# A change to a kernel

A Trainium2 kernel in raw Bass. Each change is traced through the code before it is run; then its result is given, and at the end why.

## The inputs

From the reference program:

~~~python
D_MODEL = 1024
BATCH = 1
SEQ = 1024
DEPTH = 1
MIX_WIDTH = D_MODEL
ATT_WIDTH = MIX_WIDTH // 2
RNN_WIDTH = MIX_WIDTH - ATT_WIDTH
N_ATT_HEADS = 4
ATT_HEAD_DIM = ATT_WIDTH // N_ATT_HEADS
QK_DIM = ATT_HEAD_DIM // 2
N_RNN_BLOCKS = 8
RNN_BLOCK = RNN_WIDTH // N_RNN_BLOCKS
CONV_WIDTH = 4
LRU_C = 8.0
N_GROUPS = 4
EXPERTS_PER_GROUP = 8
N_EXPERTS = N_GROUPS * EXPERTS_PER_GROUP
TOP_K = 2
EXPERT_FF = D_MODEL // 2
Q_BLOCK = 128
MOE_CHUNK = 128
NORM_EPS = 1e-6
HEAD_NORM_EPS = 1e-5
IN_COLS = 3 * ATT_WIDTH + 2 * RNN_WIDTH
kernel_name = 'hymba_diffattn_rglru_hiermoe'
_drawn_inputs = setup_inputs
def setup_inputs(seed: int = 0) -> dict:
    key = jax.random.key(seed)
    ks = jax.random.split(key, 24)
    f32 = jnp.float32
    nrm = lambda k, shape, scale: jax.random.normal(k, shape, f32) * scale
    u = jax.random.uniform(ks[12], (DEPTH, RNN_WIDTH), f32, 0.9, 0.999)
    sa = u ** (1.0 / LRU_C)
    return {
        'x': jax.random.normal(ks[0], (BATCH, SEQ, D_MODEL), f32),
        'mix_norm_w': 1.0 + nrm(ks[1], (DEPTH, D_MODEL), 0.02),
        'w_in': nrm(ks[2], (DEPTH, D_MODEL, IN_COLS), D_MODEL ** -0.5),
        'lambda_q1': nrm(ks[3], (DEPTH, QK_DIM), 0.1),
        'lambda_k1': nrm(ks[4], (DEPTH, QK_DIM), 0.1),
        'lambda_q2': nrm(ks[5], (DEPTH, QK_DIM), 0.1),
        'lambda_k2': nrm(ks[6], (DEPTH, QK_DIM), 0.1),
        'head_norm_w': 1.0 + nrm(ks[7], (DEPTH, ATT_HEAD_DIM), 0.02),
        'conv_w': nrm(ks[8], (DEPTH, CONV_WIDTH, RNN_WIDTH), CONV_WIDTH ** -0.5),
        'conv_b': nrm(ks[9], (DEPTH, RNN_WIDTH), 0.01),
        'w_rgate': nrm(ks[10], (DEPTH, N_RNN_BLOCKS, RNN_BLOCK, RNN_BLOCK), RNN_BLOCK ** -0.5),
        'b_rgate': nrm(ks[11], (DEPTH, RNN_WIDTH), 0.01),
        'w_igate': nrm(ks[13], (DEPTH, N_RNN_BLOCKS, RNN_BLOCK, RNN_BLOCK), RNN_BLOCK ** -0.5),
        'b_igate': nrm(ks[14], (DEPTH, RNN_WIDTH), 0.01),
        'lru_lambda': jnp.log(sa) - jnp.log1p(-sa),
        'w_out': nrm(ks[15], (DEPTH, MIX_WIDTH, D_MODEL), MIX_WIDTH ** -0.5),
        'ffn_norm_w': 1.0 + nrm(ks[16], (DEPTH, D_MODEL), 0.02),
        'w_router_group': nrm(ks[17], (DEPTH, D_MODEL, N_GROUPS), D_MODEL ** -0.5),
        'b_router_group': nrm(ks[18], (DEPTH, N_GROUPS), 0.01),
        'w_router_expert': nrm(ks[19], (DEPTH, D_MODEL, N_EXPERTS), D_MODEL ** -0.5),
        'b_router_expert': nrm(ks[20], (DEPTH, N_EXPERTS), 0.01),
        'w_exp_gate': nrm(ks[21], (DEPTH, N_EXPERTS, D_MODEL, EXPERT_FF), D_MODEL ** -0.5),
        'w_exp_up': nrm(ks[22], (DEPTH, N_EXPERTS, D_MODEL, EXPERT_FF), D_MODEL ** -0.5),
        'w_exp_down': nrm(ks[23], (DEPTH, N_EXPERTS, EXPERT_FF, D_MODEL), EXPERT_FF ** -0.5),
        'final_norm_w': 1.0 + nrm(jax.random.fold_in(key, 99), (D_MODEL,), 0.02),
    }
def setup_inputs(seed=0):
    import zlib
    import numpy as np
    out = dict(_drawn_inputs(seed))
    spreads = {}
    factors = {'lambda_q2': 35.024,
     'b_rgate': 35.199,
     'b_igate': 33.283,
     'b_router_group': 3.235,
     'b_router_expert': 4.45,
     'final_norm_w': 8.156}
    for name, (base, spread) in spreads.items():
        noise = np.random.default_rng([zlib.crc32(name.encode()), seed]).standard_normal(out[name].shape)
        drawn = base * np.exp(spread * noise) if base else spread * noise
        out[name] = __import__('jax').numpy.asarray(drawn.astype(out[name].dtype))
    for name, factor in factors.items():
        out[name] = (out[name] * factor).astype(out[name].dtype)
    return out
~~~

## The kernel

This version passes the check below. Parts that the changes do not touch are left out, as marked.

~~~python
from contextlib import ExitStack
import concourse.bass as bass
from concourse import mybir
P = 128
F32 = mybir.dt.float32
F32R = mybir.dt.float32r
I32 = mybir.dt.int32
U32 = mybir.dt.uint32
ALU = mybir.AluOpType
ACT = mybir.ActivationFunctionType
AX = mybir.AxisListType
SEQ = 1024
D = 1024
KT = D // P
TT = SEQ // P
HALF = 512
HEADS = 4
DH = 128
QK = 64
CT = 4
# ... lines 21 to 41 left out
        self.sem, self.count = sem, 0
def span(start, n):
    return slice(start, start + n) if isinstance(start, int) else bass.ds(start, n)
def split_products(pe, out, lh, ll, rh, rl, start, stop):
# ... lines 46 to 50 left out
    for o, h in zip(out, range(len(out))):
        last = nc_mm(o, ll, rh[h], start=False, stop=stop)
# ... lines 53 to 58 stand in the diff
ROW_WIDTH = [(TT - s) * P for s in range(TT)]
def score_products(pe, ps_s, q_of, k_of, s):
    qt = slice((TT - 1 - s) * P, (TT - s) * P)
    for lo in range(0, ROW_WIDTH[s], HALF):
        cols = slice(lo, min(lo + HALF, ROW_WIDTH[s]))
# ... lines 64 to 69 left out
def project_and_recur(nc, io, persist):
    mixT, qkvT, ident = persist["mixT"], persist["qkvT"], persist["ident"]
    with ExitStack() as ctx:
        sb = lambda name, shape, dt=F32: ctx.enter_context(nc.sbuf_tensor(name, shape, dt))
        sem = lambda name: ctx.enter_context(nc.semaphore(name))
        hT_hi = sb("hT_hi", [P, KT, SEQ], F32R)
        hT_lo = sb("hT_lo", [P, KT, SEQ], F32R)
        persist["hT"] = hT_hi, hT_lo
        raw_at = persist["raw_at"] = nc.sbuf_base
        w_raw = sb("w_raw", [P, 2, KT, 2 * P])
# ... lines 80 to 82 left out
        v_nat = persist["v_nat"]
        w_hi, w_lo = (parts[:, 1].rearrange("p c (k n) -> p c k n", n=P) for parts in (k_parts, q_parts))
        tmp_at = nc.sbuf_base
        tmp = [scratch[:, n] for scratch in persist["scratch"] for n in range(2)] + [sb("tmp", [P, SEQ])]
# ... lines 87 to 89 left out
        raw_here, high_here, low_here = (persist[n] for n in ("raw_here", "high_here", "low_here"))
        neg_max, row_sum, inv_sum, coef, lam_v, lam_in = (persist[n] for n in ("neg_max", "row_sum", "inv_sum", "coef", "lam", "lam_in"))
        gate_w = sb("gate_w", [P, CT, 2, P])
        gate_cur = sb("gate_cur", [P, 2, P])
# ... lines 94 to 115 stand in the diff
        chan_t = sem("chan_t")
        chan_ready = sem("chan_ready")
# ... lines 118 to 124 stand in the diff
        w_free = sem("w_free")
        w_hi_ready = sem("w_hi_ready")
        w_lo_ready = sem("w_lo_ready")
        proj_done = sem("proj_done")
        proj_out = sem("proj_out")
        cur_ready = sem("cur_ready")
        conv_ready = sem("conv_ready")
        gates_done = sem("gates_done")
        gates_read = sem("gates_read")
# ... lines 134 to 137 left out
        lru_done = sem("lru_done")
# ... lines 139 to 145 left out
        persist["project_sems"] = range(rows_in.num, first_exp.num + 1)
        block = ctx.enter_context(nc.Block("project"))
# ... lines 148 to 172 stand in the diff
            for c in range(2):
                sp.dma_start(w_raw[:, 0, :, c * P:(c + 1) * P], w_cols[:, :, c * HALF:c * HALF + P]).then_inc(w_in[0], 16)
# ... lines 175 to 180 stand in the diff
        def _(pool):
            pool.memset(ident[:, :], 0.0).then_inc(ident0, 1)
            pool.memset(eps[:, :], NORM_EPS).then_inc(ident0, 1)
            pool.memset(gate_w[:, :, :, :], 0.0).then_inc(ident0, 1)
            pool.wait_ge(ident0, 3)
            pool.affine_select(out=ident[:, :], in_=ident[:, :], compare_op=ALU.not_equal, fill=1.0, base=0,
                               pattern=[[-1, P]], channel_multiplier=1).then_inc(consts, 1)
            for g, src in enumerate((io["w_rgate"], io["w_igate"])):
                for b in range(2):
                    half = slice(64 * b, 64 * b + 64)
# ... lines 191 to 199 stand in the diff
            pool.wait_ge(bias_own, 1)
            pool.affine_select(out=bias8[:, :], in_=bias8[:, :], compare_op=ALU.is_ge, fill=-BIG,
                               base=SEQ - P, pattern=[[-1, SEQ]], channel_multiplier=1).then_inc(bias_own, 1)
            pool.wait_ge(bias_own, 2)
            pool.tensor_scalar(bias8[:, :], bias8[:, :], 2.0 ** (-8.0 / HEADS), 1.0,
                               ALU.mult, ALU.mult).then_inc(persist["bias_ready"], 1)
# ... lines 206 to 224 stand in the diff
                act.wait_ge(proj_done, n[0] + 1)
                act.activation(w_hi[:, c % 2], w_raw[:, c // 2, :, (c % 2) * P:(c % 2 + 1) * P],
                               ACT.Copy).then_inc(w_hi_ready, 1)
            def evacuate(n, dst, c):
                act.wait_ge(proj_done, n + 3)
                act.activation(dst, ps[c % 2][:, :, :].rearrange("p a n -> p (a n)"), ACT.Copy).then_inc(proj_out, 1)
            def gates(t):
                act.wait_ge(gates_done, t + 2)
                act.wait_ge(lru_done, t + 1)
                link(act.activation(r_sb[:, :], ps_t[0][:, :, :].rearrange("p a n -> p (a n)"), ACT.Sigmoid,
                                    bias=chan[:, t + 20:t + 21]))
                act.activation(i_sb[:, :], ps_t[1][:, :, :].rearrange("p a n -> p (a n)"), ACT.Sigmoid,
                               bias=chan[:, t + 24:t + 25]).then_inc(gates_read, 1)
                act.activation(t_sb[:, :], r_sb[:, :], ACT.Tanh, scale=soft[:, 6, t:t + 1]).then_inc(tanh_ready, 1)
# ... lines 239 to 254 stand in the diff
            for tile in range(10):
                if 0 < tile < 9:
                    split_high((tile + 1, 64 if tile == 7 else 16 * ((tile + 1) // 4 + 1)), (tile + 1) % 4)
                if tile == 9:
                    act.wait_ge(conv_ready, CT)
                    for half, side in V_PIECES:
                        act.wait_ge(w_in[side], 16 * (5 - 2 * side))
                        act.activation(wv_hi[:, side, half], w_raw[:, side, half], ACT.Copy).then_inc(w_hi_ready, 1)
                if tile > 2 and tile % 2 == 1:
                    gates(tile // 2 - 1)
# ... lines 265 to 274 stand in the diff
                    act.activation(lam_v[:, 2:4], lam_v[:, 0:2], ACT.Exp).then_inc(lam_exp, 1)
                if j == FIRST_AT:
                    act.wait_ge(raw_here, 16)
                    act.activation(ahead_first[0], ahead_raw, ACT.Copy).then_inc(high_here, 1)
                if FIRST_AT <= j < FIRST_AT + EARLY:
                    r = j - FIRST_AT
                    for c in range(2):
                        act.wait_ge(first_read, 2 * r + c + 1)
                        ins = act.activation(prob[:, r, c, 0:ROW_WIDTH[r]], prob[:, r, c, 0:ROW_WIDTH[r]], ACT.Exp,
                                             bias=neg_max[:, r, c:c + 1], scale=-1.0,
                                             accum_out=row_sum[:, r, c:c + 1])
                    ins.then_inc(first_exp, 1)
        @block.vector
        def _(dve):
# ... lines 289 to 307 stand in the diff
                                        w_hi[:, c % 2].bitcast(F32), ALU.subtract)
                ins.then_inc(w_lo_ready, 1)
                if c % 2 == 1:
# ... lines 311 to 317 stand in the diff
                for back in (1, 2, 3):
                    at = t + 4 * (3 - back)
                    link(dve.scalar_tensor_tensor(out=into[:, back:], in0=mixT[:, CT + t, 0:SEQ - back], scalar=chan[:, at:at + 1],
                                                  in1=into[:, back:], op0=ALU.mult, op1=ALU.add))
                dve.sem_inc(conv_ready, 1)
            def recur(t):
# ... lines 324 to 328 left out
                dve.wait_ge(sqrt_ready, t + 1)
                link(dve.tensor_tensor(i_sb[:, :], i_sb[:, :], t_sb[:, :], ALU.mult))
# ... lines 331 to 344 stand in the diff
            lam = chan[:, 28:32]
            link(dve.tensor_scalar(soft[:, 0, :], lam, -1.0, 0.0, ALU.mult, ALU.max))
            dve.scalar_tensor_tensor(out=soft[:, 1, :], in0=lam, scalar=-1.0, in1=lam, op0=ALU.mult,
# ... lines 348 to 370 left out
            for n, (half, side) in enumerate(V_PIECES):
                dve.wait_ge(w_hi_ready, 11 + n)
# ... lines 373 to 381 stand in the diff
            for n in range(2):
                dve.tensor_tensor_reduce(lam_in[:, 2 * n, :], lam_in[:, 2 * n, :], lam_in[:, 2 * n + 1, :], 1.0, 0.0,
                                         ALU.mult, ALU.add, lam_v[:, n:n + 1]).then_inc(lam_sums, 1)
            dve.wait_ge(lam_exp, 1)
            link(dve.tensor_tensor(lam_v[:, 4:5], lam_v[:, 3:4], lam_v[:, 2:3], ALU.subtract))
            link(dve.tensor_scalar(lam_v[:, 5:6], lam_v[:, 4:5], -LAM_INIT, None, ALU.add))
            dve.wait_ge(persist["bias_ready"], 1)
            for r in range(EARLY):
# ... lines 390 to 396 left out
                link(dve.reciprocal(inv_sum[:, r, :], row_sum[:, r, :]))
                link(dve.scalar_tensor_tensor(out=coef[:, r:r + 1], in0=row_sum[:, r, 0:1], scalar=lam_v[:, 5:6],
                                              in1=inv_sum[:, r, 1:2], op0=ALU.mult, op1=ALU.mult))
                dve.scalar_tensor_tensor(out=prob[:, r, 0, 0:w], in0=prob[:, r, 1, 0:w], scalar=coef[:, r:r + 1],
                                         in1=prob[:, r, 0, 0:w], op0=ALU.mult, op1=ALU.add)
            dve.wait_ge(high_here, 1)
# ... lines 403 to 431 stand in the diff
                pe.wait_ge(w_lo_ready, n)
                pe.wait_ge(proj_out, n)
                for k in range(KT):
                    last = split_products(pe, [ps[c % 2][:, h, :] for h in range(2)],
                                          w_hi[:, c % 2, k, :], w_lo[:, c % 2, k, :],
                                          [hT_hi[:, k, h * HALF:(h + 1) * HALF] for h in range(2)],
                                          [hT_lo[:, k, h * HALF:(h + 1) * HALF] for h in range(2)],
                                          k == 0, k == KT - 1)
                last.then_inc(proj_done, 1)
            def gates(t):
                pe.wait_ge(conv_ready, t + 1)
                pe.wait_ge(cur_ready, t + 1)
                pe.wait_ge(gates_read, t + 1)
                for g in range(2):
                    for h in range(2):
# ... lines 447 to 454 stand in the diff
                    gates((n - 3) // 2)
            for j in range(TT):
                out = ps[j % 2][:, (j // 2) % 2]
                pe.wait_ge(proj_out, 11 if j == 0 else max(12, 9 + j))
                for k in range(KT):
                    pe.wait_ge(w_lo_ready, 12 + 2 * (k // 4))
                    tokens = slice(j * P, j * P + P)
# ... lines 462 to 465 left out
                if FIRST_AT <= j < FIRST_AT + EARLY:
# ... lines 467 to 469 left out
                    score_products(pe, [bank[:, :, :].rearrange("p a n -> p (a n)") for bank in ps_t],
                                   lambda part, rows, cols: q_parts[rows, 0, part, cols],
                                   lambda part, rows, cols: k_parts[rows, 0, part, cols], j - FIRST_AT).then_inc(first_scores, 1)
AHEAD = 4 * (HEADS - 1)
def attend(nc, io, persist):
    mixT, qkvT, ident, head_ss = (persist[n] for n in ("mixT", "qkvT", "ident", "head_ss"))
    with ExitStack() as ctx:
        sb = lambda name, shape, dt=F32: ctx.enter_context(nc.sbuf_tensor(name, shape, dt))
        sem = lambda name: ctx.enter_context(nc.semaphore(name))
        q_parts, k_parts = persist["q_parts"], persist["k_parts"]
        v_nat = persist["v_nat"]
# ... lines 481 to 487 stand in the diff
        bias = [persist["bias8"][:, :], bias_odd[:, :]]
        wout_raw = persist["wout_raw"] = nc.alloc_sbuf_tensor_at("wout_raw", [P, KT, D], F32, offset=persist["wout_at"])
        neg_max, row_sum, inv_sum, coef, lam = (persist[n] for n in ("neg_max", "row_sum", "inv_sum", "coef", "lam"))
        ps_s = [ctx.enter_context(nc.psum_tensor(f"ps_s{c}", [P, SEQ], F32)) for c in range(2)]
        ps_t = ctx.enter_context(nc.psum_tensor("ps_t", [P, SEQ], F32))
        ps_o = ctx.enter_context(nc.psum_tensor("ps_o", [P, HALF], F32))
# ... lines 494 to 499 stand in the diff
        scores_read = sem("scores_read")
        exp_done = sem("exp_done")
        att_ready = sem("att_ready")
        turned = sem("turned")
# ... lines 504 to 509 left out
        w_cols = io["w_in"][0].rearrange("(k p) n -> p k n", p=P)
# ... lines 511 to 523 left out
            return None if not 0 <= head < HEADS else (h * TT + (s - k), head, e)
        def part_of(parts, buffer, part, rows=slice(0, P), cols=slice(0, SEQ)):
# ... lines 526 to 531 stand in the diff
        CHUNKS_AT = [0, 0] + [KT] * 4 + [KT // 2] * 16
        ends = [sum(CHUNKS_AT[:n + 1]) // KT - 1 if sum(CHUNKS_AT[:n + 1]) % KT == 0 else None for n in range(len(CHUNKS_AT))]
        LAST_AT = {n: g for n, g in enumerate(ends) if CHUNKS_AT[n]}
        SPLIT_AT = {2: 1, 4: 2, TT - 1: 3, TT + 4: 4, 2 * TT - 1: 5}
        @block.sync
        def _(sp):
            for f in range(2, AHEAD // 2):
                sp.wait_ge(low_here, f)
                sp.dma_start(ahead_raw, w_cols[:, :, ahead_cols(f)]).then_inc(raw_here, 16)
            sp.dma_start(persist["head_w"][:, :], io["head_norm_w"][0].partition_broadcast(P)).then_inc(persist["wout_in"], 16)
            sp.wait_ge(ahead_done, AHEAD)
            sp.dma_start(wout_raw[:, :, :], io["w_out"][0].rearrange("(k p) n -> p k n", p=P)).then_inc(persist["wout_in"], 16)
# ... lines 544 to 559 stand in the diff
                    act.activation(mixT[:, head + 4, tile_of[e] * P:tile_of[e] * P + P], ps_o[:, 0:DH], ACT.Copy,
                                   scale=inv_sum[:, e, 0:1]).then_inc(out_scaled, 1)
                if at := behind(h, s, 2):
                    n, head, e = at
                    act.wait_ge(turned, n + 1)
                    need(act, pv_done, n)
                    act.activation(attT[:, 0:width[e]], ps_t[:, 0:width[e]], ACT.Copy).then_inc(turned_out, 1)
                if at := behind(h, s, 0):
                    n, head, e = at
                    for c in range(2):
                        act.wait_ge(scores_read, 2 * n + c + 3)
                        ins = act.activation(prob[:, n % 3, c, 0:width[e]], prob[:, n % 3, c, 0:width[e]], ACT.Exp,
# ... lines 572 to 581 stand in the diff
                    act.activation(ahead_weight(f)[0], ahead_raw, ACT.Copy).then_inc(high_here, 1)
                if at := behind(h, s, 4):
                    n, head, e = at
                    act.wait_ge(out_scaled, n + 1)
                    need(act, out_squared, n - 1)
                    act.activation(junk[:, n % 2], mixT[:, head + 4, tile_of[e] * P:tile_of[e] * P + P], ACT.Square,
                                   accum_out=head_ss[:, span(head * TT + tile_of[e], 1)]).then_inc(out_squared, 1)
            act.sem_inc(exp_done, EARLY)
            pipeline(emit)
        @block.vector
        def _(dve):
            link = Link(dve, dve_own)
            dve.sem_inc(scores_read, 2 + 2 * EARLY)
            dve.sem_inc(att_ready, EARLY)
# ... lines 596 to 604 stand in the diff
                        dve.wait_ge(bias_ready, h + 1)
                    dve.wait_ge(scores_done, n + 1)
                    b = bias[head % 2][:, SEQ - width[e]:SEQ]
# ... lines 608 to 625 left out
        def _(pe):
            pe.sem_inc(scores_done, EARLY)
            chunks = [(g, k) for g in range(AHEAD) for k in range(KT)]
            def scores(h, s):
                if s == 0:
                    pe.wait_ge(ahead_out, 4 * h)
                pe.wait_ge(scores_read, 2 * (h * TT + s) + 2)
                own = h % 2
                mm = score_products(pe, ps_s, lambda part, rows, cols: part_of(q_parts, own, part, rows, cols),
                                    lambda part, rows, cols: part_of(k_parts, own, part, rows, cols), s)
                mm.then_inc(scores_done, 1)
            def project_ahead(g, k):
# ... lines 638 to 644 stand in the diff
                if k == KT - 1:
                    mm.then_inc(ahead_done, 1)
# ... lines 647 to 668 left out
def need(eng, sem, value):
    if not isinstance(value, int) or value > 0:
        eng.wait_ge(sem, value)
TILES = range(TT)
KB = 1024
# ... lines 674 to 677 left out
def mix_and_route(nc, io, persist, ctx):
    mixT, ident, head_ss, head_w = (persist[n] for n in ("mixT", "ident", "head_ss", "head_w"))
    entries, gates, extra, m = (persist[n] for n in ("entries", "gates", "extra", "main_sems"))
    hn_d, x2_d, qkvT = (persist[n] for n in ("hn_d", "x2_d", "qkvT"))
    sb = lambda name, shape, dt=F32: ctx.enter_context(nc.sbuf_tensor(name, shape, dt))
    sem = lambda name: ctx.enter_context(nc.semaphore(name))
# ... lines 684 to 688 left out
    stat = sb("stat3", [P, 3, TT])
    silu_first = sb("silu_first", [P, 1])
    eps = sb("eps3", [P, 2])
# ... lines 692 to 729 left out
    at = persist["moe_at"] = (nc.sbuf_base + 63) // 128 * 128 + 64
# ... lines 731 to 739 left out
    x_sb = here("x_sb", [P, 2, D], 84)
    x2_sb = here("x2_sb", [P, 2, D], 92)
    norm_w = here("ffn_w", [P, D], 100)
# ... lines 743 to 746 left out
    before = here("before", [P, NX, NE], 102)
# ... lines 748 to 753 left out
    x_in = [sem(f"x3_in{n}") for n in range(2)]
# ... lines 755 to 767 left out
    root_ready = sem("root3_ready")
# ... lines 769 to 803 left out
        for half in range(2):
# ... lines 805 to 843 left out
        link = Link(act, act_own)
# ... lines 845 to 887 left out
        link = Link(dve, dve_own)
# ... lines 889 to 1035 left out
        link(dve.scalar_tensor_tensor(out=diff[:, 0, :], in0=diff[:, 0, :], scalar=1.0 / SEQ, in1=swap[:, :], op0=ALU.mult, op1=ALU.mult))
# ... lines 1037 to 1039 left out
        link = Link(dve, list_own)
# ... lines 1041 to 1060 left out
        link = Link(dve, list_own)
# ... lines 1062 to 1066 left out
        link = Link(dve, list_own)
# ... lines 1068 to 1075 left out
        link(dve.scalar_tensor_tensor(out=slot_f[:, 0, 0:NX], in0=slot_f[:, 1, 0:NX], scalar=float(EPG), in1=slot_f[:, 0, 0:NX],
                                      op0=ALU.mult, op1=ALU.add))
# ... lines 1078 to 1166 left out
RING = 6
# ... lines 1168 to 1178 left out
        self.x_in = [sem(f"{tag}_x_in{p}") for p in range(buffers)]
        self.y_out = [sem(f"{tag}_y_out{p}") for p in range(buffers)]
        self.split_high = sem(f"{tag}_split_high")
        self.split_low = sem(f"{tag}_split_low")
# ... lines 1183 to 1197 left out
    for which, name in enumerate(("w_exp_gate", "w_exp_up")):
# ... lines 1199 to 1206 left out
    ident, extra, tail = persist["ident"], persist["extra"], persist["tail"]
# ... lines 1208 to 1210 left out
    at = persist["moe_at"]
    here = lambda name, shape, kb, dt=F32: nc.alloc_sbuf_tensor_at(name, shape, dt, offset=at + kb * KB)
    sem = lambda name: ctx.enter_context(nc.semaphore(name))
    w_hi = here("w5_hi", [P, RING, D], 0, F32R)
    w_lo = here("w5_lo", [P, RING, D], 24, F32R)
    x_sb = persist["x5_sb"]
# ... lines 1217 to 1226 left out
    ps_gu, ps_t, ps_y = persist["ps"][0:2], persist["ps"][2], persist["ps"][3]
# ... lines 1228 to 1238 left out
    def high(act, q, n, r, u, par):
        if n is not None:
            need(act, q.units_done, n - (RING - 1))
        act.activation(two(w_hi, r), raw_unit(u, par), ACT.Copy).then_inc(q.split_high, 1)
    def low(dve, q, n, r, u, par):
        dve.wait_ge(q.split_high, n + 1)
        dve.tensor_tensor(two(w_lo, r), raw_unit(u, par), two(w_hi, r).bitcast(F32),
                          ALU.subtract).then_inc(q.split_low, 1)
# ... lines 1247 to 1321 left out
    AHEAD = 4
# ... lines 1323 to 1341 left out
        at = lambda s: expert_of(s) if s < NE else None
# ... lines 1343 to 1351 left out
    def more_chunks(eng, body, after=None, ahead=None):
# ... lines 1353 to 1572 left out
def combine(nc, io, persist, out, ctx):
    gates, stat, eps, at = (persist[n] for n in ("gates", "stat", "norm_eps", "moe_at"))
# ... lines 1575 to 1577 left out
    norm_w = nc.alloc_sbuf_tensor_at("final_w", [P, D], F32, offset=at + 80 * KB)
    sem = lambda name: ctx.enter_context(nc.semaphore(name))
    norm_w_in = sem("final_w_in")
# ... lines 1581 to 1585 left out
    root_ready = sem("root6_ready")
# ... lines 1587 to 1591 left out
    ident, ps = persist["ident"], persist["ps"]
# ... lines 1593 to 1617 left out
        for which in range(2):
# ... lines 1619 to 1670 left out
        link = Link(dve, dve_own)
# ... lines 1672 to 1686 left out
    def squares(act):
        link = Link(act, act_own)
        link(act.activation(stat[:, 1, 0:1], eps, ACT.Sqrt))
        for t in TILES:
            act.wait_ge(sums_done if t in bank_of else sum_ready, t // 2 + 1)
            link(act.activation(y_second[:, t], summed(t), ACT.Square, accum_out=stat[:, 0, t:t + 1]))
            act.activation(stat[:, 1, t:t + 1], stat[:, 0, t:t + 1], ACT.Sqrt, bias=eps,
                           scale=1.0 / D).then_inc(root_ready, 1)
    return dict(load_x2=load_x2, let_go=let_go, load_first=load_first, load_second=load_second, load_again=load_again, store=store, await_again=await_again, sums=sums,
                add_first=add_first, add_again=add_again, finish=finish, squares=squares)
def build(nc, io, out):
    with ExitStack() as ctx:
        persist = {
            "ident": ctx.enter_context(nc.sbuf_tensor("ident", [P, P], F32)),
        }
        persist["head_ss"] = ctx.enter_context(nc.sbuf_tensor("head_ss", [P, HEADS * TT], F32))
        persist["head_w"] = ctx.enter_context(nc.sbuf_tensor("head_w", [P, DH], F32))
# ... lines 1704 to 1710 stand in the diff
        persist["extra"] = ctx.enter_context(nc.sbuf_tensor("extra", [P, NX + 1], I32))
        persist["x2_d"] = nc.dram_tensor("x2_d", (SEQ, D), F32).ap()
        persist["hn_d"] = nc.dram_tensor("hn_d", (2, SEQ, D), F32).ap()
        persist["y_d"] = nc.dram_tensor("y_d", (2 * SEQ, D), F32).ap()
# ... lines 1715 to 1718 left out
        persist["main_sems"] = StepSems(lambda name: ctx.enter_context(nc.semaphore(name)), "main", 2)
        qkvT = ctx.enter_context(nc.sbuf_tensor("qkvT", [P, 12, SEQ], F32))
# ... lines 1721 to 1728 stand in the diff
        with nc.sbuf_tensor("mixT", [P, 2 * CT, SEQ], F32) as mixT:
            persist["mixT"] = mixT
            parts_at = persist["parts_at"] = nc.sbuf_base
            with nc.sbuf_tensor("q_parts", [P, 2, 2, SEQ], F32R) as q_parts, \
                    nc.sbuf_tensor("k_parts", [P, 2, 2, SEQ], F32R) as k_parts:
# ... lines 1734 to 1742 left out
                persist["ps"] = [moe.enter_context(nc.psum_tensor(f"ps_moe{n}", [P, 2, HALF], F32)) for n in range(4)]
# ... lines 1744 to 1773 left out
def kernel(**inputs):
# ... lines 1775 to 1778 left out
    arrays, io = {}, {}
    for name in _INS:
        a = _np.ascontiguousarray(inputs[name])
        arrays[f"in_{name}"] = a
        io[name] = nc.dram_tensor(f"in_{name}", a.shape, mybir.dt.from_np(a.dtype), kind="ExternalInput").ap()
# ... lines 1784 to 1787 left out
~~~

## The check

Each version is built for the chip and then run in the instruction-level simulator with its race detector on. The run must end, and the outputs must be finite and agree with the reference within bounds. A version can fail by a data race, a semaphore race, a deadlock, NaN or inf, wrong values, a read of memory that it has not written, or a refusal by the build. The simulator fills memory that was never written with NaN and refuses most reads of bytes that still belong to an earlier tile. The race detector takes semaphore waits and drains, with what follows from them, as order. Queue order serves between TensorE's matmuls and transposes, except in the row-tile case below; on another engine it does not order a compute instruction's write after an earlier compute instruction's read, whatever the distance. It also counts as data races, when nothing orders them, two engines on one PSUM bank and 32-partition quadrant, reads included; two matmuls from different row tiles of one tiling mode into one bank and quadrant; and two Pool instructions in which different Q7 cores both read or both write the same 16 partitions, the cores being counted from each operand's start partition. A wait on an engine's compute instruction covers its earlier compute instructions. Most reads of SBUF or PSUM bytes last written under another tensor's name are refused, padding included.

## Change 1, to the kernel above

~~~diff
--- before.py
+++ after.py
@@ -53,6 +53,7 @@
     return last
 EARLY = 3
 FIRST_AT = 2
+ROOT_AT = 225216
 def ahead_cols(f):
     at = (f % 2) * HALF + (f // 2 + 1) * P
     return slice(at, at + P)
@@ -94,22 +95,25 @@
         rows = sb("rows", [32, P])
         chan = sb("chan", [P, 32])
         soft = sb("soft", [P, 8, CT])
-        stat = sb("stat", [P, 3, TT])
+        stat, root_rows = persist["token_stat"], qkvT[:, 1]
         eps = sb("eps", [P, 1])
+        norm_col = sb("norm_col", [P, KT])
         ps = [ctx.enter_context(nc.psum_tensor(f"ps_proj{n}", [P, 2, HALF], F32)) for n in range(2)]
         ps_t = [ctx.enter_context(nc.psum_tensor(f"ps_turn{n}", [P, 2, HALF], F32)) for n in range(2)]
-        junk, xn_sb, norm_w = tmp[0:2], tmp[2:4], tmp[4]
-        x_sb = lambda n: qkvT[:, span(n, 1)].rearrange("p o n -> p (o n)")
+        junk, norm_rows = tmp[0:2], tmp[4][0:KT, 0:P]
+        turn_banks = [ps_t[n][:, a] for n in range(2) for a in range(2)]
+        x_sb = lambda n: qkvT[:, n]
         conv_x = [tmp[0], qkvT[:, 0]]
         r_sb, i_sb, a_sb, t_sb = tmp[1:]
         x_tile, gate_tile = [0, 1, 4, 5], [2, 3, 6, 7]
         home = {**{n: mixT[:, CT + t] for t, n in enumerate(x_tile)}, **{n: mixT[:, t] for t, n in enumerate(gate_tile)},
                 8: qkvT[:, 4], 9: qkvT[:, 5]}
         rows_in = sem("rows_in")
-        norm_w_in = sem("norm_w_in")
+        norm_in = sem("norm_in")
         gates_in = sem("gates_in")
-        x_in = [sem(f"x_in{n}") for n in range(2)]
+        x_in = [sem(f"x_in{n}") for n in range(TT)]
         w_in = [sem(f"w_in{n}") for n in range(2)]
+        w_first = sem("w_first")
         consts = sem("consts")
         bias_own = sem("bias_own")
         ident0 = sem("ident0")
@@ -118,7 +122,12 @@
         exp_ready = sem("exp_ready")
         soft_ready = sem("soft_ready")
         root_ready = sem("root_ready")
-        xn_ready = sem("xn_ready")
+        squares_done = sem("squares_done")
+        root_out = sem("root_out")
+        root_in = sem("root_in")
+        rooted = sem("rooted")
+        norm_turned = sem("norm_turned")
+        norm_ready = sem("norm_ready")
         turned = sem("turned")
         hi_out = sem("hi_out")
         lo_out = sem("lo_out")
@@ -148,25 +157,27 @@
         w_cols = io["w_in"][0].rearrange("(k p) n -> p k n", p=P)
         @block.sync
         def _(sp):
-            for c in range(2):
-                sp.dma_start(x_sb(c), io["x"][0][c * P:(c + 1) * P, :]).then_inc(x_in[c], 16)
             def load(col, n, c):
                 sp.wait_ge(w_free, n)
                 sp.dma_start(w_raw[:, c], w_cols[:, :, bass.ds(col, 2 * P)]).then_inc(w_in[c], 16)
-            for i in range(1, TT // 2):
-                for c in range(2):
-                    sp.wait_ge(x_in[c], i * 16)
-                    sp.dma_start(x_sb(i * 2 + c), io["x"][0][bass.ds(i * (2 * P) + c * P, P), :]).then_inc(x_in[c], 16)
-                if i == 1:
-                    load(3 * HALF, 1, 0)
+            for n in range(TT):
+                sp.dma_start(x_sb(n), io["x"][0][n * P:(n + 1) * P, :]).then_inc(x_in[n], 16)
+                if n in (0, 3):
+                    c = n // 3
+                    sp.dma_start(w_raw[:, 0, :, c * P:(c + 1) * P],
+                                 w_cols[:, :, 3 * HALF + c * P:3 * HALF + (c + 1) * P]).then_inc([w_first, w_in[0]][c], 16)
+            load(4 * HALF, 2, 1)
             for src, at, n in ((io["conv_w"], 0, 16), (io["conv_b"], 16, 4), (io["b_rgate"], 20, 4),
                                (io["b_igate"], 24, 4), (io["lru_lambda"], 28, 4)):
                 flat = src.rearrange("l w (t p) -> (l w t) p", p=P) if n == 16 else \
                     src.rearrange("l (t p) -> (l t) p", p=P)
                 sp.dma_start(rows[at:at + n, :], flat).then_inc(rows_in, 16)
-            load(4 * HALF, 2, 1)
             for n, name in enumerate(("lambda_q1", "lambda_k1", "lambda_q2", "lambda_k2")):
                 sp.dma_start(persist["lam_in"][:, n, :], io[name][0].partition_broadcast(P)).then_inc(persist["lam_loaded"], 16)
+            sp.wait_ge(root_ready, 1)
+            sp.dma_start(persist["root_d"].rearrange("(t p) -> p t", p=P), stat[:, 2, :], allow_slow_non_contiguous=True).then_inc(root_out, 16)
+            sp.wait_ge(root_out, 16)
+            sp.dma_start(root_rows, persist["root_d"].partition_broadcast(P)).then_inc(root_in, 16)
             for c in range(2):
                 load((3 + c) * HALF + 2 * P, c + 3, c)
             sp.wait_ge(w_free, 5)
@@ -175,6 +186,8 @@
             for c in (1, 0):
                 load(2 * HALF + c * 2 * P, 7 - c, c)
             sp.dma_start(ahead_raw, w_cols[:, :, ahead_cols(0)]).then_inc(raw_here, 16)
+            sp.wait_ge(lru_done, CT + 1)
+            sp.dma_start(persist["root_rows"][:, :], persist["root_d"].partition_broadcast(P)).then_inc(persist["roots_kept"], 16)
             sp.wait_ge(low_here, 1)
             sp.dma_start(ahead_raw, w_cols[:, :, ahead_cols(1)]).then_inc(raw_here, 16)
         @block.gpsimd
@@ -191,9 +204,15 @@
                     pool.dma_start(gate_w[half, :, g, half],
                                    src[0].rearrange("(t b) i j -> b i t j", b=2)[b]).then_inc(gates_in, 16)
             pool.wait_ge(gates_in, 64)
-            with pool.Fori(0, CT) as t:
+            pool.wait_ge(root_in, 16)
+            for tile in range(10):
+                pool.wait_ge(proj_out, tile + 3)
+                pool.tensor_tensor(home[tile], home[tile], root_rows, ALU.mult).then_inc(rooted, 1)
+                t = tile - 1
+                if not 0 <= t < CT:
+                    continue
                 pool.wait_ge(gates_done, t + 1)
-                pool.tensor_copy(gate_cur[:, :, :], gate_w[:, bass.ds(t, 1)].rearrange("p o g j -> p (o g) j")).then_inc(cur_ready, 1)
+                pool.tensor_copy(gate_cur[:, :, :], gate_w[:, t]).then_inc(cur_ready, 1)
             pool.wait_ge(lru_done, CT + 1)
             pool.iota(bias8[:, :], [[8, SEQ]], base=-8 * (SEQ - P), channel_multiplier=-8,
                       allow_small_or_imprecise_dtypes=True).then_inc(bias_own, 1)
@@ -206,19 +225,16 @@
         @block.scalar
         def _(act):
             link = Link(act, act_own)
-            act.dma_start(norm_w[:, :], io["mix_norm_w"][0].partition_broadcast(P)).then_inc(norm_w_in, 16)
+            act.dma_start(norm_rows, io["mix_norm_w"][0].rearrange("(k p) -> k p", p=P)).then_inc(norm_in, 16)
             act.wait_ge(ident0, 3)
             link(act.activation(stat[:, 1, 0:1], eps[:, 0:1], ACT.Sqrt))
-            def square(i, c):
-                act.wait_ge(x_in[c], i * 16 + 16)
-                link(act.activation(junk[c][:, :], x_sb(i * 2 + c), ACT.Square,
-                                    accum_out=stat[:, 0, span(i * 2 + c, 1)]))
-                act.activation(stat[:, 1, span(i * 2 + c, 1)], stat[:, 0, span(i * 2 + c, 1)], ACT.Sqrt,
-                               bias=eps[:, 0:1], scale=1.0 / D).then_inc(root_ready, 1)
-            def high(i, c):
-                act.wait_ge(turned, i * 2 + (c + 3))
-                act.activation(hT_hi[:, :, span(i * 2 * P + c * P, P)],
-                               ps_t[c][:, :, :].rearrange("p a (k n) -> p (a k) n", n=P), ACT.Copy).then_inc(hi_out, 1)
+            def square(n):
+                act.wait_ge(x_in[n], 16)
+                link(act.activation(junk[n % 2][:, :], x_sb(n), ACT.Square, accum_out=stat[:, 0, n:n + 1]))
+            def high(half, k):
+                act.wait_ge(turned, half * KT + k + 1)
+                act.activation(hT_hi[:, k, half * HALF:(half + 1) * HALF], turn_banks[k % 4], ACT.Copy,
+                               scale=norm_col[:, k:k + 1]).then_inc(hi_out, 1)
             def split_high(n, c):
                 if c % 2 == 0:
                     act.wait_ge(w_in[c // 2], n[1])
@@ -239,16 +255,27 @@
                 act.activation(a_sb[:, :], r_sb[:, :], ACT.Exp, scale=soft[:, 7, t:t + 1]).then_inc(tanh_ready, 1)
                 act.wait_ge(ratio_ready, t + 1)
                 act.activation(t_sb[:, :], t_sb[:, :], ACT.Sqrt).then_inc(sqrt_ready, 1)
-                act.wait_ge(proj_out, gate_tile[t] + 3)
+                act.wait_ge(rooted, gate_tile[t] + 1)
                 act.activation(mixT[:, t], mixT[:, t], ACT.Gelu_apprx_tanh).then_inc(gelu_ready, 1)
-            square(0, 0)
-            square(0, 1)
-            for n in range(TT):
-                if n + 2 < TT:
-                    square((n + 2) // 2, n % 2)
-                high(n // 2, n % 2)
-                if n in (2, 4):
-                    split_high((n // 2 - 1, 16), n // 2 - 1)
+            square(0)
+            act.wait_ge(w_first, 16)
+            act.activation(w_hi[:, 0], w_raw[:, 0, :, 0:P], ACT.Copy).then_inc(w_hi_ready, 1)
+            square(1)
+            square(2)
+            act.wait_ge(norm_ready, 1)
+            for half in range(2):
+                for k in range(KT):
+                    if half == 0 and k == 4:
+                        act.wait_ge(w_in[0], 16)
+                        act.activation(w_hi[:, 1], w_raw[:, 0, :, P:2 * P], ACT.Copy).then_inc(w_hi_ready, 1)
+                    high(half, k)
+                if half == 0:
+                    for n in range(3, 6):
+                        square(n)
+            for n in range(6, TT):
+                square(n)
+            link(act.activation(stat[:, 1, :], stat[:, 0, :], ACT.Sqrt, bias=eps[:, 0:1], scale=1.0 / D))
+            act.sem_inc(squares_done, 1)
             act.wait_ge(chan_ready, 2)
             act.activation(soft[:, 2, :], soft[:, 1, :], ACT.Exp, scale=-1.0).then_inc(exp_ready, 1)
             act.wait_ge(soft_ready, 1)
@@ -265,10 +292,10 @@
                 evacuate(tile, home[tile], tile % 4)
             for j in range(TT):
                 act.wait_ge(proj_done, j + 13)
-                act.activation(v_nat[:, j], ps[j % 2][:, (j // 2) % 2], ACT.Copy).then_inc(proj_out, 1)
+                act.activation(v_nat[:, j], ps[j % 2][:, (j // 2) % 2], ACT.Copy, scale=stat[:, 2, j:j + 1]).then_inc(proj_out, 1)
                 if j == 0:
                     act.wait_ge(lru_done, CT + 1)
-                    act.wait_ge(proj_out, 12)
+                    act.wait_ge(rooted, 10)
                     act.activation(q_parts[:, 0, 0], qkvT[:, 4], ACT.Copy).then_inc(hi_out, 1)
                     act.activation(k_parts[:, 0, 0], qkvT[:, 5], ACT.Copy).then_inc(hi_out, 1)
                     act.wait_ge(lam_sums, 2)
@@ -289,19 +316,11 @@
             link = Link(dve, dve_own)
             dve.sem_inc(w_free, 2)
             dve.sem_inc(lru_done, 1)
-            def scale(i, c):
-                dve.wait_ge(root_ready, i * 2 + (c + 1))
-                link(dve.reciprocal(stat[:, 2, span(i * 2 + c, 1)], stat[:, 1, span(i * 2 + c, 1)]))
-                dve.wait_ge(turned, i * 2 + (c + 1))
-                dve.scalar_tensor_tensor(out=xn_sb[c][:, :], in0=x_sb(i * 2 + c),
-                                         scalar=stat[:, 2, span(i * 2 + c, 1)],
-                                         in1=norm_w[:, :], op0=ALU.mult, op1=ALU.mult).then_inc(xn_ready, 1)
-            def low(i, c):
-                dve.wait_ge(hi_out, i * 2 + (c + 1))
-                at = span(i * 2 * P + c * P, P)
-                dve.tensor_tensor(hT_lo[:, :, at], ps_t[c][:, :, :].rearrange("p a (k n) -> p (a k) n", n=P),
-                                  hT_hi[:, :, at].bitcast(F32), ALU.subtract).then_inc(lo_out, 1)
-            dve.wait_ge(norm_w_in, 16)
+            def low(half, k):
+                dve.wait_ge(hi_out, half * KT + k + 1)
+                at = slice(half * HALF, (half + 1) * HALF)
+                dve.scalar_tensor_tensor(out=hT_lo[:, k, at], in0=turn_banks[k % 4], scalar=norm_col[:, k:k + 1],
+                                         in1=hT_hi[:, k, at].bitcast(F32), op0=ALU.mult, op1=ALU.subtract).then_inc(lo_out, 1)
             def split_low(n, c):
                 dve.wait_ge(w_hi_ready, n)
                 ins = dve.tensor_tensor(w_lo[:, c % 2], w_raw[:, c // 2, :, (c % 2) * P:(c % 2 + 1) * P],
@@ -311,7 +330,7 @@
                     dve.wait_ge(w_lo_ready, n)
                     dve.sem_inc(w_free, 1)
             def convolve(t):
-                dve.wait_ge(proj_out, x_tile[t] + 3)
+                dve.wait_ge(rooted, x_tile[t] + 1)
                 into = conv_x[t % 2]
                 link(dve.tensor_scalar(into, mixT[:, CT + t], chan[:, t + 12:t + 13], chan[:, t + 16:t + 17],
                                        ALU.mult, ALU.add))
@@ -331,14 +350,17 @@
                 link(dve.tensor_tensor_scan(r_sb[:, :], a_sb[:, :], i_sb[:, :], 0.0, ALU.mult, ALU.add))
                 dve.wait_ge(gelu_ready, t + 1)
                 dve.tensor_tensor(mixT[:, t], mixT[:, t], r_sb[:, :], ALU.mult).then_inc(lru_done, 1)
-            scale(0, 0)
-            scale(0, 1)
-            for n in range(TT):
-                if n + 2 < TT:
-                    scale((n + 2) // 2, n % 2)
-                low(n // 2, n % 2)
-                if n in (2, 4):
-                    split_low(n // 2, n // 2 - 1)
+            dve.wait_ge(norm_turned, 1)
+            dve.tensor_copy(norm_col[:, :], turn_banks[3][:, 0:KT]).then_inc(norm_ready, 1)
+            dve.wait_ge(norm_ready, 1)
+            split_low(1, 0)
+            for half in range(2):
+                for k in range(KT):
+                    if half == 0 and k == 4:
+                        split_low(2, 1)
+                    low(half, k)
+            dve.wait_ge(squares_done, 1)
+            dve.reciprocal(stat[:, 2, :], stat[:, 1, :]).then_inc(root_ready, 1)
             dve.wait_ge(chan_t, 1)
             dve.tensor_copy(chan[:, :], ps_t[0][:, 0, 0:32]).then_inc(chan_ready, 1)
             dve.wait_ge(chan_ready, 1)
@@ -373,9 +395,9 @@
                 dve.tensor_tensor(wv_lo[:, side, half], w_raw[:, side, half], wv_hi[:, side, half].bitcast(F32),
                                   ALU.subtract).then_inc(w_lo_ready, 1)
             recur(CT - 1)
-            dve.wait_ge(proj_out, 12)
+            dve.wait_ge(rooted, 10)
             for n, parts in enumerate((q_parts, k_parts)):
-                dve.wait_ge(hi_out, TT + 1 + n)
+                dve.wait_ge(hi_out, 2 * KT + 1 + n)
                 dve.tensor_tensor(parts[:, 0, 1], qkvT[:, 4 + n], parts[:, 0, 0].bitcast(F32),
                                   ALU.subtract).then_inc(first_split, 1)
             dve.wait_ge(persist["lam_loaded"], 64)
@@ -403,29 +425,45 @@
             dve.tensor_tensor(ahead_first[1], ahead_raw, ahead_first[0].bitcast(F32), ALU.subtract).then_inc(low_here, 1)
         @block.tensor
         def _(pe):
-            for free, n in ((turned, 2), (lo_out, 2), (proj_done, 2), (proj_out, 2), (gates_done, 1), (gates_read, 1)):
+            for free, n in ((lo_out, 4), (proj_done, 2), (proj_out, 2), (gates_done, 1), (gates_read, 1)):
                 pe.sem_inc(free, n)
             pe.wait_ge(consts, 1)
-            def turn(i, c):
-                pe.wait_ge(xn_ready, i * 2 + (c + 1))
-                pe.wait_ge(lo_out, i * 2 + (c + 1))
-                for k in range(KT):
-                    last = pe.transpose(ps_t[c][:, k // 4, (k % 4) * P:(k % 4 + 1) * P],
-                                        xn_sb[c][:, k * P:(k + 1) * P], ident[:, :])
+            def turn(half, k):
+                pe.wait_ge(lo_out, half * KT + k + 1)
+                for n in range(4):
+                    if k == 0:
+                        pe.wait_ge(x_in[half * 4 + n], 16)
+                    last = pe.transpose(turn_banks[k % 4][:, n * P:(n + 1) * P],
+                                        x_sb(half * 4 + n)[:, k * P:(k + 1) * P], ident[:, :])
                 last.then_inc(turned, 1)
             def part(n, c, h, ks):
                 for k in ks:
+                    pe.wait_ge(lo_out, 4 + h * KT + k + 1)
                     last = split_products(pe, [ps[c % 2][:, h, :]], w_hi[:, c % 2, k, :], w_lo[:, c % 2, k, :],
                                           [hT_hi[:, k, h * HALF:(h + 1) * HALF]],
                                           [hT_lo[:, k, h * HALF:(h + 1) * HALF]], k == 0, k == KT - 1)
                 return last
-            for n in range(TT):
-                turn(n // 2, n % 2)
-                if n > 3:
-                    pe.wait_ge(lo_out, TT // 2 + 2)
-                    pe.wait_ge(w_lo_ready, n // 2 - 1)
-                    part(n // 2 - 1, n // 2 - 2, 0, range(4 * (n % 2), 4 * (n % 2) + 4))
-            pe.wait_ge(lo_out, TT + 2)
+            pe.wait_ge(norm_in, 16)
+            pe.transpose(turn_banks[3][:, 0:KT], norm_rows, ident[0:KT, 0:KT]).then_inc(norm_turned, 1)
+            pe.wait_ge(norm_ready, 1)
+            for k in range(4):
+                turn(0, k)
+            pe.wait_ge(w_lo_ready, 1)
+            for k in range(KT):
+                part(1, 0, 0, [k])
+                if k < 4:
+                    turn(0, k + 4)
+            pe.wait_ge(w_lo_ready, 2)
+            for k in range(KT):
+                part(2, 1, 0, [k])
+                if k > 3:
+                    turn(1, k - 4)
+            for k in range(KT):
+                if k < 4:
+                    turn(1, k + 4)
+                last = part(1, 0, 1, [k])
+            last.then_inc(proj_done, 1)
+            pe.wait_ge(lo_out, 4 + 2 * KT)
             pe.wait_ge(rows_in, 80)
             pe.transpose(ps_t[0][:, 0, 0:32], rows[:, :], ident[0:32, 0:32]).then_inc(chan_t, 1)
             def tile(n, c):
@@ -447,8 +485,7 @@
                         last = pe.matmul(ps_t[g][:, h, :], gate_cur[:, g, :], conv_x[t % 2][:, h * HALF:(h + 1) * HALF],
                                          start=True, stop=True)
                 last.then_inc(gates_done, 1)
-            for c in range(2):
-                part(c + 1, c, 1, range(KT)).then_inc(proj_done, 1)
+            part(2, 1, 1, range(KT)).then_inc(proj_done, 1)
             for n in range(3, 11):
                 tile(n, (n - 1) % 4)
                 if n % 2 == 1:
@@ -481,7 +518,7 @@
         hT_hi, hT_lo = persist["hT"]
         prob, ahead_raw, ahead_first = (persist[n] for n in ("prob", "ahead_raw", "ahead_first"))
         raw_here, high_here, low_here = (persist[n] for n in ("raw_here", "high_here", "low_here"))
-        attT = qkvT[:, 6]
+        attT, root_rows = qkvT[:, 6], persist["root_rows"]
         ahead_w = nc.alloc_sbuf_tensor_at("ahead_w", [P, 2, 2, KT, P], F32R, offset=persist["raw_at"])
         bias_odd = nc.alloc_sbuf_tensor_at("bias_odd", [P, SEQ], F32, offset=persist["free_at"])
         junk = nc.alloc_sbuf_tensor_at("junk", [P, 2, DH], F32, offset=persist["free_at"] + SEQ * 4)
@@ -494,6 +531,7 @@
         ps_a = ctx.enter_context(nc.psum_tensor("ps_a", [P, HALF], F32))
         bias_ready = persist["bias_ready"]
         ahead_done = sem("ahead_done")
+        ahead_read = sem("ahead_read")
         ahead_high = sem("ahead_high")
         ahead_out = sem("ahead_out")
         scores_done = sem("scores_done")
@@ -526,6 +564,8 @@
             return parts[rows, span(buffer, 1), part, cols].rearrange("p o n -> p (o n)")
         def ahead_weight(f):
             return ahead_first if f == 0 else [ahead_w[:, f % 2, side] for side in range(2)]
+        def ahead_full(g):
+            return mixT[:, 2 * CT - 1, g % 2 * HALF:(g % 2 + 1) * HALF]
         def ahead_home(g, part):
             parts = (q_parts, k_parts)[g // 2 % 2]
             return parts[:, (g // 4 + 1) % 2, part, g % 2 * HALF:(g % 2 + 1) * HALF]
@@ -544,16 +584,27 @@
         @block.gpsimd
         def _(pool):
             pool.sem_clear(persist["project_sems"])
+            def low(g):
+                pool.wait_ge(ahead_high, g + 1)
+                pool.tensor_tensor(ahead_home(g, 1), ahead_full(g), ahead_home(g, 0).bitcast(F32), ALU.subtract).then_inc(ahead_out, 1)
             for h in range(1, HEADS):
+                for g in range(4 * h - 8 if h > 1 else 0, 4 * h - 4):
+                    low(g)
                 pool.wait_ge(bias_ready, h)
                 if h > 1:
                     pool.wait_ge(scores_read, 2 * (h - 1) * TT + 2)
                 pool.tensor_scalar(bias[h % 2], bias[(h - 1) % 2], 2.0 ** (-8.0 / HEADS), 1.0,
                                    ALU.mult, ALU.mult).then_inc(bias_ready, 1)
+            for g in range(AHEAD - 4, AHEAD):
+                low(g)
         @block.scalar
         def _(act):
             def emit(h, s):
                 step = h * TT + s
+                if (g := LAST_AT.get(step - 1)) is not None:
+                    act.wait_ge(ahead_read, g + 1)
+                    need(act, scores_done, g // 4 * TT)
+                    act.activation(ahead_home(g, 0), ahead_full(g), ACT.Copy).then_inc(ahead_high, 1)
                 if at := behind(h, s, 3):
                     n, head, e = at
                     act.wait_ge(pv_done, n + 1)
@@ -572,10 +623,6 @@
                                              bias=neg_max[:, e, c:c + 1], scale=-1.0,
                                              accum_out=row_sum[:, e, c:c + 1])
                     ins.then_inc(exp_done, 1)
-                if (g := LAST_AT.get(step)) is not None:
-                    act.wait_ge(ahead_done, g + 1)
-                    need(act, scores_done, g // 4 * TT)
-                    act.activation(ahead_home(g, 0), ps_a[:, :], ACT.Copy).then_inc(ahead_high, 1)
                 if f := SPLIT_AT.get(step):
                     act.wait_ge(raw_here, 16 * f + 16)
                     need(act, ahead_done, 2 * f - 2 if f > 2 else 0)
@@ -596,9 +643,12 @@
             def emit(h, s):
                 step = h * TT + s
                 if (g := LAST_AT.get(step - 1)) is not None:
-                    dve.wait_ge(ahead_high, g + 1)
-                    dve.tensor_tensor(ahead_home(g, 1), ps_a[:, :], ahead_home(g, 0).bitcast(F32),
-                                      ALU.subtract).then_inc(ahead_out, 1)
+                    tokens = slice(g % 2 * HALF, (g % 2 + 1) * HALF)
+                    if g == 0:
+                        dve.wait_ge(persist["roots_kept"], 16)
+                    dve.wait_ge(ahead_done, g + 1)
+                    need(dve, ahead_out, g - 1)
+                    dve.tensor_tensor(ahead_full(g), ps_a[:, :], root_rows[:, tokens], ALU.mult).then_inc(ahead_read, 1)
                 if at := behind(h, s, 0):
                     n, head, e = at
                     if s == 0:
@@ -638,7 +688,7 @@
                 high, low = ahead_weight(g // 2)
                 if k == 0:
                     pe.wait_ge(low_here, g // 2 + 1)
-                    need(pe, ahead_out, g)
+                    need(pe, ahead_read, g)
                 tokens = slice(g % 2 * HALF, (g % 2 + 1) * HALF)
                 mm = split_products(pe, [ps_a[:, :]], high[:, k], low[:, k], [hT_hi[:, k, tokens]], [hT_lo[:, k, tokens]],
                                     k == 0, k == KT - 1)
@@ -1704,7 +1754,7 @@
         persist["gates"] = ctx.enter_context(nc.sbuf_tensor("gates", [P, 2, TT], F32))
         persist["lam_in"] = ctx.enter_context(nc.sbuf_tensor("lam_in", [P, 4, QK], F32))
         for name, shape in (("neg_max", [P, TT, 2]), ("row_sum", [P, TT, 2]), ("inv_sum", [P, TT, 2]),
-                            ("coef", [P, TT]), ("lam", [P, 8])):
+                            ("coef", [P, TT]), ("lam", [P, 8]), ("token_stat", [P, 4, TT])):
             persist[name] = ctx.enter_context(nc.sbuf_tensor(name, shape, F32))
         persist["lam_loaded"] = ctx.enter_context(nc.semaphore("lam_loaded"))
         persist["bias_ready"] = ctx.enter_context(nc.semaphore("bias_ready"))
@@ -1721,8 +1771,10 @@
         persist["qkvT"] = qkvT
         persist["v_nat"] = qkvT[:, 8:12].rearrange("p t n -> p (t n)").rearrange("p (k n) -> p k n", n=HALF)
         persist["prob"] = nc.alloc_sbuf_tensor_at("prob", [P, 3, 2, SEQ], F32, offset=nc.sbuf_base - 12 * SEQ * 4)
+        persist["root_rows"] = nc.alloc_sbuf_tensor_at("root_rows", [P, SEQ], F32, offset=ROOT_AT)
+        persist["root_d"] = nc.dram_tensor("root_d", (SEQ,), F32).ap()
         persist["ahead_raw"] = qkvT[:, 7].rearrange("p (k n) -> p k n", n=P)
-        for name in ("raw_here", "high_here", "low_here"):
+        for name in ("roots_kept", "raw_here", "high_here", "low_here"):
             persist[name] = ctx.enter_context(nc.semaphore(name))
         mix_at = persist["mix_at"] = nc.sbuf_base
         persist["wout_at"] = mix_at + 76672
~~~

### Trace

1. Diff in order.
 - `ROOT_AT = 225216`: fixed SBUF address.
 - `stat` becomes `persist["token_stat"]`, project `root_rows` = `qkvT[:, 1]`, new `norm_col`, `norm_rows` in `tmp[4]`, four `turn_banks` over `ps_t`.
 - Eight `x_in`, plus `w_first`, `squares_done`, `root_out`, `root_in`, `rooted`, `norm_turned`, `norm_ready`.
 - SP loads all x at once, writes `root_d`, reads it back twice.
 - Pool multiplies each `home[tile]` by `root_rows` between gate copies.
 - ACT and DVE split per (half, k) with `norm_col`; v is scaled by `stat[:, 2, j]`.
 - PE interleaves transposes and products.
 - Attend: DVE scales `ps_a` into `ahead_full` (`mixT[:, 7]`), ACT makes high, Pool makes low; `ahead_read`, `roots_kept`.

2. Start. `norm_rows` [8,128] arrives on `norm_in`. PE transposes it into `turn_banks[3][:, 0:KT]`, DVE copies to `norm_col`, and PE and ACT wait `norm_ready` 1 while DVE waits on it too. So `turn(0,3)` cannot overwrite bank 3 early, and every reader of `norm_col` is ordered.

3. Turn banks. `lo_out` starts at 4. `turn(0,0..3)` needs 1..4 and passes; `turn(0,4)` needs 5, which is `low(0,0)`, the earlier user of bank 0; `turn(1,0)` needs 9, which is `low(0,4)`; `turn(1,7)` needs 16, `low(1,3)`. ACT reads after `turned`, DVE after `hi_out`, so no two engines meet in a bank. `low` has one PSUM tensor input, which is legal for VectorE.

4. Products. `part(1,0,0,[k])` waits 5+k, which is `low(0,k)`; half 1 waits 13+k, `low(1,k)`, whose transpose PE has already issued. `split_low(1,0)` precedes the lows and needs `w_hi_ready` 1, set by ACT after `square(0)`. `split_low(2,1)` at k=4 pairs with ACT's copy at k=4. Then `w_free` is 3, as `load(..., 3, 0)` needs. `w_in[0]` receives 16 from the second half-load, so later thresholds keep their count. The start has no cycle.

5. Root path. Each `square` is linked; the final Sqrt is linked before `act.sem_inc(squares_done, 1)`. `link` itself is in left-out lines, but the same form precedes `dve.sem_inc(conv_ready, 1)`. DVE's reciprocal increments `root_ready`; SP writes `root_d`, waits `root_out` 16, then reads into `qkvT[:, 1]`. Is x tile 1 still being read? The lows imply its transposes ended and `squares_done` implies its Square ended. For v, ACT reads `stat[:, 2, j]` after `chan_ready` 2, issued by DVE after the reciprocal and covering it.

6. Pool loop for deadlock. Tile 0: `proj_out` 3, `rooted` 1. Tile 1: `proj_out` 4, t=0, `gates_done` 1 is already there, `cur_ready` 1. Tile 2: `rooted` 3, then waits `gates_done` 2, PE's `gates(0)` after n=3; that needs `conv_ready` 1, hence `rooted` 1. ACT's `gates(0)` at tile 3 needs `rooted` 3, incremented before Pool blocks. Tile 4: `rooted` 5, then waits `gates_done` 4, from PE `gates(2)` after n=7; only afterwards comes `rooted` 6.

7. Can that block `convolve(3)`, which needs `rooted` 6? PE's `tile(7)` needs `w_lo_ready` 7. If DVE put `split_low(7, ...)` after `convolve(3)`, a cycle would arise. DVE's order is in left-out lines. ACT splits n=7 high at tile 5, before the evacuation of tile 5 that `convolve(3)` needed earlier, so a matching DVE order is satisfied. `gates(2)` also needs `gates_read` 3, which ACT gives in `gates(1)` before evacuating tile 5. No printed line shows a cycle; the hidden order is a residual risk. The last gate: `gates(3)` needs `rooted` 8, tile 7 evacuated earlier.

8. Buffers of the project phase. Pool's last read of `qkvT[:, 1]` gives `rooted` 10; DVE waits for it before the early scores write `prob` on rows 0 to 5. ACT waits `rooted` 10 before copying `qkvT[:, 4]` and `[:, 5]`. `hi_out` 17 and 18 follow sixteen highs, matching `2 * KT + 1 + n`.

9. `ROOT_AT`: 225216 + 4096 = 229312, under 229376 (224 KiB). The Trainium skill counts 16 KiB per partition as DMA scratch; whether this build's allocator takes that range is not printed. The project tensors and `bias8`/`free_at` cannot be summed from printed lines. SP waits `lru_done` 5, after which `rows`, `chan`, `soft`, `gate_w` and `norm_col` have no printed reader; ACT's `soft` reads precede `gelu_ready`, which DVE awaits. The bytes are read in attend under the same name, after `roots_kept` 16. Overlap with attend's `junk` cannot be settled here.

10. Attend chunk order. `LAST_AT` ends g=0..3 at n=2..5, then g=4 at 7, up to g=11 at 21. Step 3: DVE waits `ahead_done` 1, writes `ahead_full(0)`, `ahead_read` 1; ACT makes high; Pool low. PE's g=1 needs `ahead_read` 1, so `ps_a` is free. For g=2 DVE needs `ahead_out` 1: `low(0)` is done, and it waited `ahead_high` 1, covering ACT's read of the buffer.

11. Pool range: h=1 gives an empty range, h=2 gives 0..3, h=3 gives 4..7, tail 8..11. Is `low(4)` held too long? It follows `scores_read` 18, DVE's head 0 (8 + 2·5 = 18). DVE at step 8 (g=4) needs only `ahead_out` 3; step 12 (g=6) needs 5, after head 0. At step 20, g=10 needs 9, that is `low(8)`, after `scores_read` 34, met at step 15. No cycle.

12. `mixT[:, 7]` becomes head 3's output. ACT writes it only after `pv_done` for head 3, and PE's scores of head 3 wait `ahead_out` 12, so Pool's last low is past. `ahead_home` buffers of head 0 are rewritten after `scores_done` 8; Pool inherits that through `ahead_high`. Pool touches SBUF only.

13. Arithmetic. The norm weight is folded per channel into hT; the per-token root multiplies q, k, x and gate tiles along columns and v along partitions. All ten first tiles, all eight v tiles and all twelve ahead chunks get the root exactly once. Values agree with the previous form up to rounding.

14. Weighing. No printed line gives a race, cycle or wrong value. The riskiest new access is the DMA to `ROOT_AT`, closed on its visible side by `sp.wait_ge(lru_done, CT + 1)` and `roots_kept`; next is Pool's gate wait ahead of `rooted` 6. The forecast is a pass, with hidden placement and the hidden DVE order as the doubts.

Verdict before the run: it passes the check (chance of passing: 75 in 100).

### Result

The version passed the check. It also gave the right result on a Trainium2 chip.

## Why change 1 passed

A near version failed with a data race:

~~~text
RaceCondition: Single-core race (core 0)
WRITE(root_rows_50) without proper synchronization with prior op READ(rows) which is PE instruction #138, but this WRITE is only synchronized with PE instructions through #122. The current op is SDMA packets on HWDGE queue of SP (qSPDynamicHW) engines 0,1,2,3,4,5,6,7,8,9,10,11,12,13,14,15 (#21 on engine 0).
Prior Instruction I-803 :  PE Matmult wait:S[rows_in]>=80 out=[dt.float32@ps_turn0_set:[[1024, 128], [1, 32]]] in=[dt.float32@ident_set:[[128, 32], [1, 32]], dt.float32@rows_set:[[128, 32], [1, 128]]] start_tensor_calc=True stop_tensor_calc=True is_transpose=True tile_size=(32, 128) tile_position=(0, 0)  update:S[chan_t]++1
[cut]
~~~

From that version to this one (the hunks that bear on the fault; 3 others are left out):

~~~diff
--- before.py
+++ after.py
@@ -96,5 +96,5 @@
         chan = sb("chan", [P, 32])
         soft = sb("soft", [P, 8, CT])
-        stat, root_rows = persist["token_stat"], persist["root_rows"]
+        stat, root_rows = persist["token_stat"], qkvT[:, 1]
         eps = sb("eps", [P, 1])
         norm_col = sb("norm_col", [P, KT])
@@ -178,5 +178,5 @@
             sp.dma_start(persist["root_d"].rearrange("(t p) -> p t", p=P), stat[:, 2, :], allow_slow_non_contiguous=True).then_inc(root_out, 16)
             sp.wait_ge(root_out, 16)
-            sp.dma_start(root_rows[:, :], persist["root_d"].partition_broadcast(P)).then_inc(root_in, 16)
+            sp.dma_start(root_rows, persist["root_d"].partition_broadcast(P)).then_inc(root_in, 16)
             for c in range(2):
                 load((3 + c) * HALF + 2 * P, c + 3, c)
@@ -187,4 +187,6 @@
                 load(2 * HALF + c * 2 * P, 7 - c, c)
             sp.dma_start(ahead_raw, w_cols[:, :, ahead_cols(0)]).then_inc(raw_here, 16)
+            sp.wait_ge(lru_done, CT + 1)
+            sp.dma_start(persist["root_rows"][:, :], persist["root_d"].partition_broadcast(P)).then_inc(persist["roots_kept"], 16)
             sp.wait_ge(low_here, 1)
             sp.dma_start(ahead_raw, w_cols[:, :, ahead_cols(1)]).then_inc(raw_here, 16)
@@ -643,4 +645,6 @@
                 if (g := LAST_AT.get(step - 1)) is not None:
                     tokens = slice(g % 2 * HALF, (g % 2 + 1) * HALF)
+                    if g == 0:
+                        dve.wait_ge(persist["roots_kept"], 16)
                     dve.wait_ge(ahead_done, g + 1)
                     need(dve, ahead_out, g - 1)
@@ -1771,5 +1775,5 @@
         persist["root_d"] = nc.dram_tensor("root_d", (SEQ,), F32).ap()
         persist["ahead_raw"] = qkvT[:, 7].rearrange("p (k n) -> p k n", n=P)
-        for name in ("raw_here", "high_here", "low_here"):
+        for name in ("roots_kept", "raw_here", "high_here", "low_here"):
             persist[name] = ctx.enter_context(nc.semaphore(name))
         mix_at = persist["mix_at"] = nc.sbuf_base
~~~

The riskiest place is the fixed buffer at `ROOT_AT`. The near version's message shows it shares bytes with `rows`. There SP loaded `root_rows` right after `sp.wait_ge(root_out, 16)`. That load follows `root_ready`, so it follows DVE's reciprocal and the last `low`. PE's transpose of `rows`, the matmul with `wait:S[rows_in]>=80`, comes after those lows, and nothing made the DMA wait for it. The message names exactly this pair: the write to `root_rows_50` against PE instruction #138, with order known only through #122.

This version puts the early copy in `qkvT[:, 1]`, which held x tile 1. The readers of that tile are ACT's Square, covered by `dve.wait_ge(squares_done, 1)`, and PE's transposes, covered through `turned`, `hi_out` and the lows. Both precede `root_ready`.

The load at `ROOT_AT` now stands behind `sp.wait_ge(lru_done, CT + 1)`. That value, 5, comes from DVE after `dve.wait_ge(chan_t, 1)`, and `chan_t` is the increment of the very transpose in the message. The attend block reads the buffer only after `roots_kept` 16.

The deciding rule, that between a DMA and an engine only semaphore waits and drains, with what follows from them, order accesses to the same bytes, comes from the check's text and is what the message applies.

The trace in hindsight. The forecast was right. Step 9 decided it: it found `sp.wait_ge(lru_done, CT + 1)` ahead of the load and named `rows` among the buffers finished by then; step 5 closed the early copy in `qkvT[:, 1]`. Recounted: 225216 + 4096 = 229312, below 229376; `lru_done` 1 + 4 = 5; `scores_read` 8 + 2·5 = 18 and 8 + 2·13 = 34.

Step 7 rested on DVE's hidden order, step 9 on hidden placement, step 11 on the hidden `scores_read` increments, and step 5 on the hidden `Link`. The simulator pass settles those orders and the placement for the check. The right result on the chip was reported separately. The near version's message also shows that the overlap with `rows` was real in that version.

To carry over. When a buffer is placed at a fixed address that may overlay scratch of the running phase, check that its first DMA write waits on something that follows the last reader of each tensor that may lie there, on every engine, here PE's transpose of `rows`.
